# A change to a kernel

A Trainium2 kernel in raw Bass. Each change is traced through the code before it is run; then its result is given, and at the end why.

## The inputs

From the reference program:

~~~python
D_MODEL = 1024
BATCH = 1
SEQ = 256
DEPTH = 2
N_EVEN = (DEPTH + 1) // 2
N_ODD = DEPTH // 2
D_FF = 2816
N_MOD = 9
EPS = 1e-6
ATT_HEADS = 4
ATT_QK_DIM = 64
ATT_V_DIM = 2 * ATT_QK_DIM
QK_COLS = ATT_HEADS * 2 * ATT_QK_DIM
ATT_WIDTH = ATT_HEADS * ATT_V_DIM
Q_BLOCK = 128
POOL_WINDOWS = (2, 4, 8, 16)
POOL_GROUPS = len(POOL_WINDOWS)
POOL_WIDTH = D_MODEL // 2
POOL_GROUP_DIM = POOL_WIDTH // POOL_GROUPS
AB_IN_WIDTH = 2 * QK_COLS + ATT_WIDTH + POOL_WIDTH
MIX_WIDTH = ATT_WIDTH + POOL_WIDTH
CONV_WIDTH = D_MODEL
CONV_K = 3
DN_HEADS = 4
DN_HEAD_DIM = 128
DN_KEY_DIM = DN_HEADS * DN_HEAD_DIM
DN_VAL_DIM = DN_HEADS * DN_HEAD_DIM
DN_CONV = 4
DN_CHUNK = 64
CV_CHANNELS = 512
CV_KERNEL = 31
MLA_HEADS = 4
MLA_Q_LORA = 384
MLA_KV_LORA = 256
MLA_NOPE = 128
MLA_ROPE = 64
MLA_V = 128
ATTN_BLOCK = 128
ROPE_THETA = 10000.0
N_BRANCHES = 3
DEEPNORM_ALPHA = (2 * DEPTH) ** 0.25
DEEPNORM_BETA = (8 * DEPTH) ** -0.25
NORM_EPS = 1e-5
D_IN = sum(IN_SIZES)
def setup_inputs(seed=0):
    out = dict(first_inputs(seed))
    for name, value in second_inputs(seed + 1).items():
        if name != "x":
            out[name + "_2"] = value
    return out
def setup_inputs(seed=0):
    import zlib
    import numpy as np
    out = dict(_drawn_inputs(seed))
    spreads = {}
    factors = {'qk_norm_g': 3.956,
     'lambda_q1': 8.0,
     'lambda_q2': 2.885,
     'subln_g': 2.708,
     'b_gate_2': 8.0,
     'dn_a_log_2': 4.011,
     'dn_dt_bias_2': 3.927,
     'dn_norm_w_2': 8.0,
     'cv_glu_b_2': 8.0,
     'cv_dw_b_2': 8.0,
     'cv_ln_g_2': 8.0,
     'cv_ln_b_2': 8.0,
     'cv_b_pw2_2': 8.0,
     'mla_q_norm_w_2': 8.0,
     'mla_w_uq_2': 2.761,
     'mla_kv_norm_w_2': 8.0}
    for name, (base, spread) in spreads.items():
        noise = np.random.default_rng([zlib.crc32(name.encode()), seed]).standard_normal(out[name].shape)
        drawn = base * np.exp(spread * noise) if base else spread * noise
        out[name] = jnp.asarray(drawn.astype(out[name].dtype))
    for name, factor in factors.items():
        out[name] = (out[name] * factor).astype(out[name].dtype)
    return out
~~~

## The kernel

This version passes the check below. Parts that the changes do not touch are left out, as marked.

~~~python
import math
from contextlib import ExitStack
import concourse.bass as bass
from concourse import mybir
F32 = mybir.dt.float32
F32R = mybir.dt.float32r
BF16 = mybir.dt.bfloat16
I32 = mybir.dt.int32
ALU = mybir.AluOpType
ACT = mybir.ActivationFunctionType
AX = mybir.AxisListType.X
ds = bass.ds
P = 128
T = 256
TT = T // P
D = 1024
KT = D // P
DFF = 2816
PAIRS = DFF // 256
# ... lines 20 to 22 left out
QK_DIM = 64
A_EPS = 1e-6
# ... lines 25 to 35 left out
A_CHUNKS = 4 * FFN_CH + A0_CH + A1_CH
# ... lines 37 to 42 left out
MIX_MEM = 12288
def block_kernel(nc, a, out):
    keep = ExitStack()
    with keep:
        def sb(name, shape, dt=F32):
            return keep.enter_context(nc.sbuf_tensor(name, shape, dt))
        def sem(name):
            return keep.enter_context(nc.semaphore(name))
# ... lines 51 to 58 left out
        work = sb("work", [P, KT, T])
        silu_g = sb("silu_g", [P, 2 * T])
        hid = sb("hid", [P, 2 * T])
# ... lines 62 to 64 left out
        ones = sb("ones", [P, P])
        zeros = sb("zeros", [P, 512], BF16)
        diag = sb("diag", [P, 16, P])
        moment = sb("moment", [P, 32])
        rstd = sb("rstd", [P, 32])
        half_neg = sb("half_neg", [P, 32])
        cmask = sb("cmask", [P, T])
        small = sb("small", [P, 16])
        masked = sb("masked", [P, 2, 2, T])
        probs = sb("probs", [P, 2, 2, T])
        weights = sb("weights", [P, T])
# ... lines 76 to 80 left out
        mix_mem = sb("mix_mem", [P, MIX_MEM])
# ... lines 82 to 84 left out
        inv_freq = sb("inv_freq", [64, 3])
        cos_t = sb("cos_t", [64, T])
        sin_t = sb("sin_t", [64, T])
        cols1 = sb("cols1", [P, 106])
# ... lines 89 to 98 left out
        def flat(t):
            names = " ".join(f"d{i}" for i in range(len(t.shape) - 1))
            return t[:].rearrange(f"p {names} -> p ({names})") if len(t.shape) > 2 else t[:]
# ... lines 102 to 126 left out
        lam_prod = carve(2, parts=QK_DIM)
        lam = carve(4)
# ... lines 129 to 131 left out
        v_tok = carve(TT, 512)
        u_in = carve(4, T)
        win = [carve(4, T) for _ in range(2)]
# ... lines 135 to 140 stand in the diff
        qkv = carve(12, T)
# ... lines 142 to 150 left out
        z_act, glu = shaped(flat(masked), (4, T)), shaped(flat(probs), (4, T))
        conv = shaped(flat(diag)[:, 8 * P:16 * P], (4, T))
# ... lines 153 to 165 left out
        q_rope = shaped(flat(out_sb)[0:64, :], (HEADS, T))
        rot_q = shaped(flat(masked)[0:64, :], (HEADS, T))
        rot_k = weights[0:64, :]
        par = flat(out_sb)
        w_kr = shaped(par[:, 0:512], (KT, 64))
# ... lines 171 to 180 stand in the diff
        lo_ready = sem("lo_ready")
# ... lines 182 to 188 left out
        lam_exp = sem("lam_exp")
# ... lines 190 to 198 left out
        squares = sem("squares")
# ... lines 200 to 207 stand in the diff
        gate_read = sem("gate_read")
# ... lines 209 to 233 left out
        lam_done = sem("lam_done")
        lam_mm = sem("lam_mm")
# ... lines 236 to 240 left out
        lay_cols = sem("lay_cols")
# ... lines 242 to 281 left out
        rope_in = sem("rope_in")
        rope_sin = sem("rope_sin")
        rope_pow = sem("rope_pow")
        rope_conv = sem("rope_conv")
# ... lines 286 to 291 left out
        B0 = A_CHUNKS
# ... lines 293 to 308 left out
        def bc(ap, shape):
            return ap.broadcast_to(list(shape))
# ... lines 311 to 318 left out
        def call_x(l, j):
            return 7 + 3 * l + j
        def call_n(l, j):
            return 6 + 3 * l + j
# ... lines 323 to 333 left out
        CB_GATE, CB_GLU, CB_DW, CB_LNG, CB_LNB, CB_PW2, CB_QN, CB_KVN, CB_DN = 48, 72, 80, 84, 88, 92, 100, 103, 105
        block = keep.enter_context(nc.Block())
        @block.sync
        def _(sp):
# ... lines 338 to 352 left out
            def ffn(wg, wu, wd):
                load(cols_of(wg, 0), KT)
                load(cols_of(wu, 0), KT)
                def pair(i):
                    load(cols_of(wg, i * 256 + 256), KT)
                    load(cols_of(wu, i * 256 + 256), KT)
                    load(rows_of(wd, i), 2)
                base = at.turns
                pair(0)
                with sp.Fori(1, PAIRS - 1) as i:
                    at.turns = base + i - 1
                    pair(i)
                    at.n -= 3
                at.turns = base
                at.n += 3 * (PAIRS - 2)
                load(rows_of(wd, PAIRS - 1), 2)
# ... lines 369 to 432 left out
            sp.wait_ge(stored, 16 * TT)
        @block.gpsimd
        def _(pool):
# ... lines 436 to 466 left out
            for j, name in enumerate(("lambda_q1", "lambda_k1", "lambda_q2", "lambda_k2")):
                pool.dma_start(lam_in[:, j:j + 1], a[name].rearrange("o p -> p o")).then_inc(params2_in, 16)
            pool.dma_start(pool_w[:, :, :], a["pool_w"].rearrange("o g c d -> c (o g) d")).then_inc(params2_in, 16)
            def power(call, n, ready=moments, done=rstd_ready):
                pool.wait_ge(ready, call + 1)
# ... lines 472 to 477 stand in the diff
                    g.tensor_tensor(x_lo[:, k, :], whole[:, k, :], x_hi[:, k, :].bitcast(F32), ALU.subtract)\
                        .then_inc(x_lo_ready, 1)
            def ada_group(f):
                grp = group_of(f)
                if grp is None:
# ... lines 483 to 491 left out
            def windows():
                pool.wait_ge(evac, 8)
                for n, width in enumerate(WINDOWS):
# ... lines 495 to 497 left out
                    g.tensor_tensor(dst[:, n:4, half:T], src[:, n:4, half:T], src[:, n:4, 0:T - half], ALU.add)
                    g.tensor_copy(dst[:, n:4, 0:half], src[:, n:4, 0:half])
                    pool.drain()
                    g.tensor_tensor(inv_count[:, n, :], dst[:, n, :], inv_count[:, n, :], ALU.mult)
# ... lines 502 to 526 stand in the diff
            g.memset(rot[:], 0.0)
# ... lines 528 to 552 left out
            g.tensor_copy(inv_freq[:, 1:2], count_b[:])
            pool.drain()
            g.tensor_scalar(inv_freq[:, 1:2], inv_freq[:, 1:2], -1.0 / 32, None, ALU.mult)
            pool.drain()
# ... lines 557 to 562 stand in the diff
            with pool.Fori(0, 2) as l:
                pool.wait_ge(x_lo_ready, l * 24 + 56)
                for name, r0, n in (("ln1_g_2", 0, 8), ("ln1_b_2", 8, 8), ("ln2_g_2", 16, 8), ("ln2_b_2", 24, 8),
                                    ("ln3_g_2", 32, 8), ("ln3_b_2", 40, 8), ("b_gate_2", CB_GATE, 24),
                                    ("cv_glu_b_2", CB_GLU, 8), ("cv_dw_b_2", CB_DW, 4), ("cv_ln_g_2", CB_LNG, 4),
# ... lines 568 to 575 left out
                pool.dma_start(w_ab[:, :, :], w_in[:, :, C_AB:C_AB + 8]).then_inc(lay_small, 16)
# ... lines 577 to 583 stand in the diff
                for sh in range(TAPS):
                    j = TAPS - 1 - sh
                    if sh == 24:
                        head_power(call_h(l, 1), 8)
# ... lines 588 to 598 stand in the diff
                    if sh:
                        for t in (2, 3):
                            g.tensor_tensor(conv[:, t, sh:T], conv[:, t, sh:T], ptmp[:, t - 2, 0:T - sh], ALU.add)
# ... lines 602 to 606 left out
                pool.dma_start(ukv[:, :, :], a["mla_w_ukv_2"][ds(l, 1)].rearrange("o (k p) n -> p (o k) n", p=P))\
# ... lines 608 to 616 stand in the diff
            at = Place()
# ... lines 618 to 627 left out
            def cols_chunk(bank, vh, vl, kt=KT, n=256, waits=None, order=None, first=0):
# ... lines 629 to 632 left out
                for m in range(n // P):
                    dst = ps[:, bank + m // 2, T * (m % 2):T * (m % 2) + T]
                    for i, k in enumerate(order):
                        if m == 0 and waits is not None:
                            waits(i)
                        last = split_mm(dst, h[:, k, m * P:m * P + P], lw[:, k, m * P:m * P + P],
                                        vh[:, first + k, :], vl[:, first + k, :], i == 0, i == kt - 1)
# ... lines 640 to 646 stand in the diff
                lw = w_lo[s][:].rearrange("p (k n) -> p k n", k=2)
                for m in range(KT):
                    for k in range(2):
                        last = split_mm(acc(m), h[:, k, m * P:m * P + P], lw[:, k, m * P:m * P + P],
# ... lines 651 to 658 stand in the diff
                with pe.Fori(0, PAIRS - 1) as i:
                    at.turns = base + i
                    pe.wait_ge(gate_read, f * PAIRS + i + 1)
                    cols_chunk(0, x_hi, x_lo)
                    pe.wait_ge(hid_made, f * PAIRS + i + 1)
                    cols_chunk(1, x_hi, x_lo)
                    down_chunk(f, i)
                    at.n -= 3
                at.turns = base
                at.n += 3 * (PAIRS - 1)
# ... lines 669 to 675 stand in the diff
                for j in range(width):
                    for t in range(KT):
# ... lines 678 to 699 stand in the diff
                    for t in range(TT):
                        c = i * TT + t
                        last = pe.matmul(ps[:, bank, c:c + 1], src[:, i, t * P:t * P + P], ones[:, 0:1],
                                         start=True, stop=True)
                last.then_inc(hd_stats, 1)
            def head_rows(call, n, bank):
                pe.wait_ge(hd_diag, call + 1)
# ... lines 707 to 741 left out
            pe.wait_ge(x_in, 16 * TT)
            for m in range(KT):
                for t in range(TT):
# ... lines 745 to 753 stand in the diff
                    if j >= 3:
# ... lines 755 to 783 left out
                def score(h, b, bank):
                    for j in range(2):
                        part = slice(64 * j, 64 * j + 64)
# ... lines 787 to 797 left out
                order = [4, 5, 6, 7, 0, 1, 2, 3]
# ... lines 799 to 804 stand in the diff
                        pe.wait_ge(c_copied, j)
# ... lines 806 to 819 left out
                at.n += 9
# ... lines 821 to 840 stand in the diff
                evac0 = call_e(l, 0)
# ... lines 842 to 1013 left out
                branch(2, 0)
# ... lines 1015 to 1020 stand in the diff
                def turn_params():
                    pe.wait_ge(lay_rows, l * (17 * 16) + 17 * 16)
# ... lines 1023 to 1035 stand in the diff
                    last = pe.transpose(ps[:, 4 + 2 * t + m // 4, (m % 4) * P:(m % 4) * P + P],
# ... lines 1037 to 1040 left out
        def _(act):
# ... lines 1042 to 1051 left out
            def ahead(n):
                while at.n < min(n, limit[0]):
                    convert()
            def chunk_done(n):
                act.wait_ge(chunk_used, 3 * at.turns + (n + 1))
            def sq(n, call, b=None):
                for m in range(KT):
                    if b is not None and m % 2 == 0:
                        ahead(b + m // 2 + 3)
                    act.wait_ge(x_new, call * 8 + (m + 1))
                    f(work[:, m, :], x[:, m, :], ACT.Square).then_inc(squares, 1)
            def norm_out(n, shift, dst, gain=lambda k: 1.0):
                for k in range(KT):
                    act.wait_ge(scaled, n * 8 + (k + 1))
                    f(x_hi[:, k, :], work[:, k, :], ACT.Identity, bias=shift(k), scale=gain(k))
                    f(dst[:, k, :], work[:, k, :], ACT.Identity, bias=shift(k), scale=gain(k)).then_inc(x_hi_ready, 1)
            def ffn(b, call):
                def first_half(i, g):
                    chunk_done(g)
                    if not (isinstance(i, int) and i == 0):
                        act.wait_ge(hid_made, call * PAIRS + i)
                    f(silu_g[:], ps[:, 0, :], ACT.Silu).then_inc(gate_read, 1)
                def rounded(i):
                    act.wait_ge(hid_made, call * PAIRS + (i + 1))
                    f(hid_hi[:], hid[:].rearrange("p (k n) -> p k n", k=2), ACT.Copy).then_inc(hid_hi_ready, 1)
                ahead(b + 3)
                first_half(0, b)
                ahead(b + 5)
                rounded(0)
                base = at.turns
                with act.Fori(1, PAIRS - 1) as i:
                    at.turns = base + i - 1
                    first_half(i, b + 2)
                    convert()
                    convert()
                    chunk_done(b + 4)
                    rounded(i)
                    convert()
                    at.n -= 3
                at.turns = base
                at.n += 3 * (PAIRS - 2)
                last = b + 2 + 3 * (PAIRS - 2)
                first_half(PAIRS - 1, last)
                ahead(last + 5)
                chunk_done(last + 2)
                rounded(PAIRS - 1)
                ahead(last + 6)
# ... lines 1099 to 1129 left out
            def mix_a0(b):
# ... lines 1131 to 1146 left out
                for i in range(4):
                    src = ps[:, 2 + i // 2, T * (i % 2):T * (i % 2) + T]
                    col = a_cols[:, 49 + i:50 + i]
# ... lines 1150 to 1155 left out
            def mix_a1(b):
                for j in range(4):
# ... lines 1158 to 1160 left out
                        act.wait_ge(cx_read, j)
# ... lines 1162 to 1167 stand in the diff
            norm_out(0, shift_of(0), work)
            ffn(0, 0)
            sq(1, 1)
            act.wait_ge(mod_ready, 2)
            norm_out(1, shift_of(1), work)
            act.wait_ge(lam_mm, 1)
            f(lam[:, 1:3], ps[:, 2, 400:402], ACT.Exp).then_inc(lam_exp, 1)
            ahead(A_MIX[0] + 3)
            mix_a0(A_MIX[0])
            sq(2, 2, A_MIX[0] + 8)
            ahead(A_FFN[1] + 3)
            norm_out(2, shift_of(2), work)
            ffn(A_FFN[1], 1)
# ... lines 1181 to 1192 left out
            ffn(A_FFN[3], 3)
# ... lines 1194 to 1202 stand in the diff
                    return ps[:, g % 3, :]
# ... lines 1204 to 1224 left out
                for g in range(6):
# ... lines 1226 to 1234 left out
                    if g == 3:
                        act.wait_ge(ab_mm, l + 1)
                        f(ab[:], ps[:, 3, 0:16].rearrange("p (t n) -> p t n", t=TT), ACT.Copy).then_inc(ab_copied, 1)
                        act.wait_ge(kr_mm, l + 1)
                        f(k_rope[:], ps[0:64, 4, 0:T], ACT.Copy).then_inc(ab_copied, 1)
                    if g == 4:
# ... lines 1241 to 1243 left out
                        f(gl[:, 4, 0:4], head_par[:, 0, :], ACT.Exp).then_inc(ab_exp, 1)
# ... lines 1245 to 1294 left out
                f(work[:, 4:8, :], conv[:], ACT.Square).then_inc(hd_sq, 1)
# ... lines 1296 to 1322 left out
            with act.Fori(0, 2) as l:
# ... lines 1324 to 1326 left out
                col = lambda c0: (lambda k: cols1[:, c0 + k:c0 + k + 1])
                ffn(B0, l * 2 + 4)
                sq(call_n(l, 0), call_x(l, 0))
                act.wait_ge(lay_cols, l + 1)
# ... lines 1331 to 1343 left out
        def _(dve):
# ... lines 1345 to 1353 left out
            def ahead(n):
                while at.n < min(n, limit[0]):
                    convert()
# ... lines 1357 to 1360 left out
            def make_diag(n, done):
                v.tensor_tensor(diag[:, 0:n, :], bc(ident[:].unsqueeze(1), (P, n, P)),
                                bc(rstd[:, 0:n].unsqueeze(2), (P, n, P)), ALU.mult).then_inc(done, 1)
            def mean_moments(bank, n, eps, done):
                v.tensor_scalar(small[:, 0:4], ps[:, bank, 0:4], 1.0 / n, None, ALU.mult)
                dve.drain()
                v.tensor_tensor(small[:, 4:6], small[:, 2:4], small[:, 2:4], ALU.mult)
                dve.drain()
                v.tensor_tensor(small[:, 6:8], small[:, 0:2], small[:, 4:6], ALU.subtract)
                dve.drain()
                v.tensor_scalar(moment[:, 0:2], small[:, 6:8], 0.0, eps, ALU.max, ALU.add).then_inc(done, 1)
            def mean_scales():
                v.scalar_tensor_tensor(out=rstd[:, 2:4], in0=small[:, 2:4], scalar=-1.0, in1=rstd[:, 0:2],
                                       op0=ALU.mult, op1=ALU.mult)
# ... lines 1375 to 1400 stand in the diff
                    v.scalar_tensor_tensor(out=x[:, m, :], in0=acc(m), scalar=gate_col[:, n, m:m + 1], in1=x[:, m, :],
                                           op0=ALU.mult, op1=ALU.add).then_inc(x_new, 1)
            def residual_b(scale, call, last):
                for m in range(KT):
                    acc_done(call, m, last)
                    v.scalar_tensor_tensor(out=x[:, m, :], in0=x[:, m, :], scalar=scale, in1=acc(m),
                                           op0=ALU.mult, op1=ALU.add).then_inc(x_new, 1)
# ... lines 1408 to 1414 left out
            def ada_steps(grp, k, js):
# ... lines 1416 to 1418 left out
                for j in js:
# ... lines 1420 to 1428 left out
                    else:
                        v.scalar_tensor_tensor(out=ada_acc[:, j, :], in0=ada_raw[slot], scalar=ck,
                                               in1=ada_acc[:, j, :], op0=ALU.mult, op1=ALU.add).then_inc(ada_used, 1)
# ... lines 1432 to 1445 left out
            def ffn(b, call, grp=None):
                def made(i, g):
                    dve.drain()
                    dve.wait_ge(gate_read, call * PAIRS + (i + 1))
                    chunk_done(g + 1)
                    if not (isinstance(i, int) and i == 0):
                        dve.wait_ge(hid_hi_ready, call * PAIRS + i)
                    v.tensor_tensor(hid[:], silu_g[:], ps[:, 1, :], ALU.mult).then_inc(hid_made, 1)
                def rest(i):
                    dve.wait_ge(hid_hi_ready, call * PAIRS + (i + 1))
                    lo_of(hid_lo[:], hid[:].rearrange("p (k n) -> p k n", k=2), hid_hi[:]).then_inc(hid_lo_ready, 1)
# ... lines 1457 to 1498 left out
            def acc_done(call, m, last):
                if m in (0, 2, 4):
                    dve.wait_ge(acc_ready, call * 3 + (m // 2 + 1))
                elif m == 6:
                    chunk_done(last)
            def attention(item0, heads, scale):
# ... lines 1505 to 1519 left out
                def weight(it):
# ... lines 1521 to 1534 left out
                    v.scalar_tensor_tensor(out=weights[:, 0:n], in0=probs[:, par, 0, 0:n], scalar=recips[:, it, 0:1],
                                           in1=weights[:, 0:n], op0=ALU.mult, op1=ALU.add).then_inc(at_weights, 1)
# ... lines 1537 to 1541 left out
            def y_rest(count, whole, pair):
                dve.wait_ge(y_hi_ready, count)
                sl = slice(2 * pair, 2 * pair + 2)
                lo_of(y_lo[:, sl, :], whole[:, sl, :], y_hi[:, sl, :]).then_inc(y_lo_ready, 1)
            def head_scales(call, bank, n, inv, eps):
                dve.wait_ge(hd_stats, call + 1)
                v.tensor_scalar(moment[:, 0:n], ps[:, bank, 0:n], inv, eps, ALU.mult, ALU.add).then_inc(hd_moment, 1)
                dve.wait_ge(hd_rstd, call + 1)
# ... lines 1550 to 1582 left out
            def mix_a0(b):
                for j in range(8):
                    ahead(b + j + 3)
                    if j == 5:
                        head_scales(0, 4, 32, 1.0 / QK_DIM, A_EPS)
                        v.tensor_copy(bc_half[:].rearrange("p i (s n) -> p (i s) n", s=2),
                                      bc(rstd[:].unsqueeze(2), (P, 32, 64))).then_inc(hd_diag, 1)
                dve.wait_ge(lam_exp, 1)
# ... lines 1591 to 1606 left out
                for i in range(2):
                    v.scalar_tensor_tensor(
                        out=work[:, 2 * i:2 * i + 2, :], in0=out_sb[:, 2 * i:2 * i + 2, :], scalar=sub_gain[:, 0:1],
                        in1=ps[:, 6 + i, :].rearrange("p (k n) -> p k n", k=2), op0=ALU.mult, op1=ALU.mult)\
# ... lines 1611 to 1616 stand in the diff
                    op0=ALU.mult, op1=ALU.add).then_inc(x_new, 1)
            def mix_a1(b):
                for j in range(4):
# ... lines 1620 to 1626 left out
                    for tap in range(3):
                        for i in range(2):
                            t = 2 * j + i
                            col = a_cols[:, 53 + 8 * tap + t:54 + 8 * tap + t]
                            if tap == 0:
                                v.tensor_scalar(work[:, t, :], vpad[:, i, 0:T], col, None, ALU.mult)
                            else:
                                v.scalar_tensor_tensor(out=work[:, t, :], in0=vpad[:, i, tap:T + tap], scalar=col,
                                                       in1=work[:, t, :], op0=ALU.mult, op1=ALU.add)
# ... lines 1636 to 1638 left out
                    v.tensor_tensor(work[:, 2 * j:2 * j + 2, :], work[:, 2 * j:2 * j + 2, :],
# ... lines 1640 to 1645 stand in the diff
            norm_a(2)
            ffn(A_FFN[1], 1, 2)
            residual_a(2, 1, A_FFN[1] + FFN_CH - 1)
            norm_a(3)
            ffn(A_FFN[2], 2, 3)
# ... lines 1651 to 1654 left out
            residual_chunks(A_MIX[1] + 12, gated(4))
# ... lines 1656 to 1683 stand in the diff
                    dve.wait_ge(evac, call_e(l, g + 1))
                def log_decay():
                    dve.wait_ge(ab_exp, l + 1)
                    v.tensor_scalar(gl[:, 5, :], gl[:, 2, :], 2.0, None, ALU.add)
                    v.tensor_scalar(gl[:, 10, :], gl[:, 3, :], 1.0, None, ALU.add)
# ... lines 1689 to 1713 left out
                def taps(n):
                    for sh in range(tap_at[0], tap_at[0] + n):
                        j = TAPS - 1 - sh
                        for t in (0, 1):
                            wcol = cols3[:, 4 * j + t:4 * j + t + 1]
# ... lines 1719 to 1765 left out
                v.tensor_copy(diag[:, 8:16, :], bc(gl[:, 10, :].unsqueeze(2), (P, 8, P))).then_inc(g_ready, 1)
                ahead(n0 + 12)
                evacuated(9)
                v.tensor_tensor(glu[:, 0:2, :], glu[:, 0:2, :], sig[:], ALU.mult).then_inc(glu_ready, 1)
# ... lines 1770 to 1782 left out
                v.tensor_tensor(glu[:, 2:4, :], glu[:, 2:4, :], sig[:], ALU.mult).then_inc(glu_ready, 1)
# ... lines 1784 to 1802 left out
                for c in range(2):
                    col = gl[:, 8, 4:8] if c == 0 else gl[:, 7, 0:4]
# ... lines 1805 to 1837 left out
                for i in range(2):
                    sl = slice(2 * i, 2 * i + 2)
# ... lines 1840 to 1843 left out
                    v.tensor_tensor(work[:, sl, :], work[:, sl, :], z_act[:, sl, :], ALU.mult).then_inc(y_made, 1)
# ... lines 1845 to 1878 left out
                v.tensor_tensor(merged[:], merged[:], gate[:], ALU.add).then_inc(branch_free, 1)
# ... lines 1880 to 1882 left out
                v.tensor_scalar(moment[:, 2:4], ps[:, 3, 2:4], 1.0 / 256, B_EPS, ALU.mult, ALU.add).then_inc(hd_moment, 1)
# ... lines 1884 to 1901 left out
                v.tensor_tensor(k_rope[:], k_rope[:], rot_k, ALU.add).then_inc(rope_done, 1)
# ... lines 1903 to 1908 left out
                for i in range(5):
                    if i < 4:
                        sl = slice(2 * i, 2 * i + 2)
# ... lines 1912 to 1914 left out
                        v.tensor_tensor(merged[:, sl, :], merged[:, sl, :], gate[:, sl, :], ALU.add).then_inc(y_made, 1)
                    if i:
                        y_rest(call_y(l, 6 + i), merged, i - 1)
                residual_chunks(n0 + 35, lambda m: v.scalar_tensor_tensor(
                    out=x[:, m, :], in0=x[:, m, :], scalar=ALPHA, in1=acc(m), op0=ALU.mult, op1=ALU.add)
                    .then_inc(x_new, 1))
            with dve.Fori(0, 2) as l:
# ... lines 1922 to 1934 stand in the diff
                mix_b(l)
                norm_b(call_n(l, 1), B_EPS)
                ffn(B_FFN[1], l * 2 + 5)
# ... lines 1938 to 1955 left out
~~~

## The check

Each version is built for the chip and then run in the instruction-level simulator with its race detector on. The run must end, and the outputs must be finite and agree with the reference within bounds. A version can fail by a data race, a semaphore race, a deadlock, NaN or inf, wrong values, a read of memory that it has not written, or a refusal by the build. The simulator fills memory that was never written with NaN and refuses most reads of bytes that still belong to an earlier tile. The race detector takes semaphore waits and drains, with what follows from them, as order. Queue order serves between TensorE's matmuls and transposes, except in the row-tile case below; on another engine it does not order a compute instruction's write after an earlier compute instruction's read, whatever the distance. It also counts as data races, when nothing orders them, two engines on one PSUM bank and 32-partition quadrant, reads included; two matmuls from different row tiles of one tiling mode into one bank and quadrant; and two Pool instructions in which different Q7 cores both read or both write the same 16 partitions, the cores being counted from each operand's start partition. A wait on an engine's compute instruction covers its earlier compute instructions. Most reads of SBUF or PSUM bytes last written under another tensor's name are refused, padding included.

## Change 1, to the kernel above

~~~diff
--- before.py
+++ after.py
@@ -135,6 +135,7 @@
         count_i = carve(T).bitcast(I32)
         c_sb = carve(2, T)
         x_rows = shaped(flat(diag), (TT, D))
+        var_row, mean_row, square_row, rstd_row = (flat(diag)[:, T * i:T * i + T] for i in range(4))
         bc_half = diag
         carve = Carve()
         bmat = carve(8, P)
@@ -171,10 +172,10 @@
         w_ab = shaped(par[:, 512:576], (KT, 8))
         rows1, rows2, rows3 = par[0:106, 576:704], par[0:48, 704:832], par[0:124, 832:960]
         y_rows = shaped(flat(mix_mem)[:, 12288 - 2048:12288], (TT, D))
-        level_tmp = mix_mem[:, 0:P]
-        rope_k = mix_mem[0:64, P:P + T].bitcast(I32)
-        count_b = mix_mem[0:64, 3 * P:3 * P + 1].bitcast(I32)
-        pos_i = hid[0:64, 0:T].bitcast(I32)
+        level_tmp = weights[:, 0:P]
+        count_b = weights[0:64, P:P + 1].bitcast(I32)
+        pos_i, angle, turns_f = flat(masked)[0:64, 0:T].bitcast(I32), probs[0:64, 0, 0, :], probs[0:64, 0, 1, :]
+        rope_k = probs[0:64, 1, 0, :].bitcast(I32)
         ps = keep.enter_context(nc.psum_tensor("ps", [P, 8, 512], F32))
         landed = [sem(f"landed{i}") for i in range(RING)]
         hi_ready = sem("hi_ready")
@@ -200,8 +201,6 @@
         stats = sem("stats")
         moments = sem("moments")
         rstd_ready = sem("rstd_ready")
-        diag_ready = sem("diag_ready")
-        rows_ready = sem("rows_ready")
         scaled = sem("scaled")
         x_hi_ready = sem("x_hi_ready")
         x_lo_ready = sem("x_lo_ready")
@@ -472,6 +471,9 @@
                 g.tensor_tensor(rstd[:, 0:n], moment[:, 0:n], half_neg[:, 0:n], ALU.pow).then_inc(done, 1)
             def head_power(call, n):
                 power(call, n, hd_moment, hd_rstd)
+            def norm_power(n):
+                pool.wait_ge(moments, n + 1)
+                g.tensor_tensor(rstd_row, var_row, bc(half_neg[:, 0:1], (P, T)), ALU.pow).then_inc(rstd_ready, 1)
             def x_lo_parts(call, whole):
                 for k in range(KT):
                     pool.wait_ge(x_hi_ready, call * 8 + (k + 1))
@@ -502,25 +504,22 @@
                 pool.drain()
                 last = g.tensor_tensor(inv_count[:], inv_count[:], u_in[:], ALU.subtract)
                 last.then_inc(pooled, 1)
-            power(0, 2)
+            norm_power(0)
             x_lo_parts(0, work)
             ada_group(0)
-            power(1, 2)
+            norm_power(1)
             x_lo_parts(1, work)
             head_power(0, 32)
             windows()
             head_power(1, 8)
-            power(2, 2)
+            norm_power(2)
             x_lo_parts(2, work)
             ada_group(1)
-            power(3, 2)
+            norm_power(3)
             x_lo_parts(3, work)
             ada_group(2)
-            power(4, 2)
+            norm_power(4)
             x_lo_parts(4, work)
-            power(5, 2)
-            x_lo_parts(5, work)
-            x_lo_parts(6, x)
             pool.drain()
             g.memset(levels[:], 0.0)
             g.memset(tri[:], 1.0)
@@ -557,6 +556,9 @@
             g.tensor_tensor(inv_freq[:, 2:3], inv_freq[:, 0:1], inv_freq[:, 1:2], ALU.pow)
             pool.dma_start(pos_i, bc(a["positions_2"], (64, T))).then_inc(rope_in, 16)
             pool.drain().then_inc(rope_pow, 1)
+            norm_power(5)
+            x_lo_parts(5, work)
+            x_lo_parts(6, x)
             def vec(name, l):
                 w = a[name]
                 return w[ds(l, 1), :].rearrange("o (r p) -> (o r) p", p=P)
@@ -577,7 +579,7 @@
                 pool.dma_start(w_kr[:, :, :], w_in[:, :, C_KR:C_KR + 64]).then_inc(lay_small, 16)
                 pool.dma_start(head_par[:, 0, :], bc(a["dn_a_log_2"][ds(l, 1), :], (P, 4))).then_inc(lay_small, 16)
                 pool.dma_start(head_par[:, 1, :], bc(a["dn_dt_bias_2"][ds(l, 1), :], (P, 4))).then_inc(lay_small, 16)
-                power(call_n(l, 0), 2)
+                norm_power(call_n(l, 0))
                 x_lo_parts(call_x(l, 0), x)
                 head_power(call_h(l, 0), 16)
                 pool.wait_ge(glu_ready, l * 2 + 2)
@@ -588,11 +590,9 @@
                     for t in (2, 3):
                         wcol = cols3[:, 4 * j + t:4 * j + t + 1]
                         if sh == 0:
-                            if t == 2:
-                                g.tensor_copy(conv[:, 2:4, :], glu[:, 2:4, :])
-                                pool.drain()
-                            g.tensor_scalar(conv[:, t, :], conv[:, t, :], wcol,
-                                            cols1[:, CB_DW + t:CB_DW + t + 1], ALU.mult, ALU.add)
+                            g.tensor_tensor(conv[:, t, :], glu[:, t, :], bc(wcol, (P, T)), ALU.mult)
+                            pool.drain()
+                            g.tensor_scalar(conv[:, t, :], conv[:, t, :], cols1[:, CB_DW + t:CB_DW + t + 1], None, ALU.add)
                         else:
                             g.tensor_scalar(ptmp[:, t - 2, 0:T - sh], glu[:, t, 0:T - sh], wcol, None, ALU.mult)
                     pool.drain()
@@ -608,9 +608,9 @@
                     .then_inc(mla_w, 16)
                 head_power(call_h(l, 2), 2)
                 head_power(call_h(l, 3), 4)
-                power(call_n(l, 1), 2)
+                norm_power(call_n(l, 1))
                 x_lo_parts(call_x(l, 1), x)
-                power(call_n(l, 2), 2)
+                norm_power(call_n(l, 2))
                 x_lo_parts(call_x(l, 2), x)
         @block.tensor
         def _(pe):
@@ -640,7 +640,20 @@
                 used(last)
             def x_waits(call):
                 return lambda k: pe.wait_ge(x_lo_ready, call * 8 + (k + 1))
-            def down_chunk(call, i, last_pair=False):
+            def norm_stats(n, with_mean, tiles):
+                for m in tiles:
+                    pe.wait_ge(squares, n * 8 + (m + 1))
+                    if with_mean:
+                        pe.matmul(ps[:, 3, 0:T], ones[:], x[:, m, :], start=(m == 0), stop=(m == KT - 1),
+                                  skip_group_check=True)
+                    last = pe.matmul(ps[:, 2, 0:T], ones[:], work[:, m, :], start=(m == 0), stop=(m == KT - 1),
+                                     skip_group_check=True)
+                    if m == KT - 1:
+                        last.then_inc(stats, 1)
+            def clear_sums():
+                for b in range(4, 8):
+                    pe.matmul(ps[:, b, :], zeros[:, 0:P], zeros[:], start=True, stop=True, skip_group_check=True)
+            def down_chunk(call, i, last_pair=False, norm_n=None, with_mean=False):
                 s = take()
                 pe.wait_ge(hid_lo_ready, call * PAIRS + i + 1)
                 h = w_hi[s][:].rearrange("p (k n) -> p k n", k=2)
@@ -651,8 +664,10 @@
                                         hid_hi[:, k, :], hid_lo[:, k, :], False, False)
                     if last_pair and m in (1, 3, 5):
                         last.then_inc(acc_ready, 1)
+                    if norm_n is not None and m in (3, 5):
+                        norm_stats(norm_n, with_mean, (m - 3, m - 2))
                 used(last)
-            def ffn(f, call, before_last=None):
+            def ffn(f, call, norm_n, with_mean=False, before_last=None):
                 cols_chunk(0, x_hi, x_lo, waits=x_waits(call))
                 cols_chunk(1, x_hi, x_lo)
                 base = at.turns
@@ -669,7 +684,7 @@
                 pe.wait_ge(hid_made, f * PAIRS + PAIRS)
                 if before_last:
                     before_last()
-                down_chunk(f, PAIRS - 1, True)
+                down_chunk(f, PAIRS - 1, True, norm_n, with_mean)
             def mod_sums(grp):
                 width, unit0 = GROUPS[grp][1], GROUPS[grp][2]
                 pe.wait_ge(ada_used, unit0 + 8 * width)
@@ -678,22 +693,6 @@
                         last = pe.matmul(ps[:, 1, j * KT + t:j * KT + t + 1], ada_acc[:, j, t * P:t * P + P],
                                          ones[:, 0:1], start=True, stop=True)
                 last.then_inc(mod_summed, 1)
-            def norm(n, call, with_mean, then_ffn=True):
-                for m in range(KT):
-                    pe.wait_ge(squares, n * 8 + (m + 1))
-                    for t in range(TT):
-                        last = pe.matmul(ps[:, 2, t:t + 1], work[:, m, t * P:t * P + P], ones[:, 0:1],
-                                         start=(m == 0 and t == 0), stop=(m == KT - 1), skip_group_check=True)
-                        if with_mean:
-                            last = pe.matmul(ps[:, 2, 2 + t:3 + t], x[:, m, t * P:t * P + P], ones[:, 0:1],
-                                             start=False, stop=(m == KT - 1), skip_group_check=True)
-                last.then_inc(stats, 1)
-                if then_ffn:
-                    for b in range(4, 8):
-                        pe.matmul(ps[:, b, :], zeros[:, 0:P], zeros[:], start=True, stop=True, skip_group_check=True)
-                pe.wait_ge(diag_ready, n + 1)
-                w = (2 if with_mean else 1) * TT
-                pe.matmul(ps[:, 3, 0:w * P], ones[:], diag[:, 0:w, :], start=True, stop=True).then_inc(rows_ready, 1)
             def head_sums(tiles, src, bank, ready, value):
                 pe.wait_ge(ready, value)
                 for i in range(tiles):
@@ -745,9 +744,10 @@
                     last = pe.transpose(acc(m)[:, t * P:t * P + P], x_rows[:, t, m * P:m * P + P], ident[:])
                 last.then_inc(x_turned, 1)
             mod_sums(0)
-            norm(0, 0, False)
-            ffn(0, 0, lambda: mod_sums(1))
-            norm(1, 1, False, False)
+            norm_stats(0, False, range(KT))
+            clear_sums()
+            ffn(0, 0, 1, False, lambda: mod_sums(1))
+            norm_stats(1, False, range(4, KT))
             def mix_a0():
                 for j in range(8):
                     bank = j % 3
@@ -799,6 +799,8 @@
                 for j in range(4):
                     cols_chunk(4 + j, y_hi, y_lo, order=order,
                                waits=(lambda i: pe.wait_ge(y_lo_ready, i // 2 + 1)) if j == 0 else None)
+                    if j:
+                        norm_stats(2, False, (2 * j - 2, 2 * j - 1))
             def mix_a1():
                 def turn(j, first):
                     if not first:
@@ -821,20 +823,24 @@
                 for j in range(4):
                     cols_chunk(4 + j, y_hi, y_lo,
                                waits=(lambda i: pe.wait_ge(y_lo_ready, 4 + i // 2 + 1)) if j == 0 else None)
+                    if j:
+                        norm_stats(5, False, (2 * j - 2, 2 * j - 1))
             pe.wait_ge(lam_done, 1)
             pe.matmul(ps[:, 2, 400:402], ones[0:64, :], lam_prod[:], start=True, stop=True).then_inc(lam_mm, 1)
             mix_a0()
-            norm(2, 2, False)
-            ffn(1, 2, lambda: mod_sums(2))
-            norm(3, 3, False)
-            ffn(2, 3, lambda: mod_sums(3))
-            norm(4, 4, False, False)
+            norm_stats(2, False, (6, 7))
+            clear_sums()
+            ffn(1, 2, 3, False, lambda: mod_sums(2))
+            norm_stats(3, False, range(4, KT))
+            clear_sums()
+            ffn(2, 3, 4, False, lambda: mod_sums(3))
+            norm_stats(4, False, range(4, KT))
             mix_a1()
-            norm(5, 5, False)
-            ffn(3, 5)
+            norm_stats(5, False, (6, 7))
+            clear_sums()
+            ffn(3, 5, None)
             pe.wait_ge(x_new, 6 * 8 + 8)
-            for b in range(4, 8):
-                pe.matmul(ps[:, b, :], zeros[:, 0:P], zeros[:], start=True, stop=True, skip_group_check=True)
+            clear_sums()
             assert at.n == A_CHUNKS
             def mix_b(l):
                 x_c = call_x(l, 0)
@@ -1015,6 +1021,8 @@
                 for j in range(4):
                     cols_chunk(4 + j, y_hi, y_lo,
                                waits=(lambda i: pe.wait_ge(y_lo_ready, call_y(l, 6) + i // 2 + 1)) if j == 0 else None)
+                    if j:
+                        norm_stats(call_n(l, 1), True, (2 * j - 2, 2 * j - 1))
             with pe.Fori(0, 2) as l:
                 at.turns = l * LAYER_TURNS
                 at.n = B0
@@ -1023,13 +1031,15 @@
                     pe.transpose(ps[:, 2, 0:106], rows1[:], ident[0:106, 0:106])
                     pe.transpose(ps[:, 2, 128:176], rows2[:], ident[0:48, 0:48])
                     pe.transpose(ps[:, 2, 256:380], rows3[:], ident[0:124, 0:124]).then_inc(lay_turned, 1)
-                ffn(l * 2 + 4, l * 3 + 6, turn_params)
-                pe.wait_ge(lay_cols, l + 1)
-                norm(call_n(l, 0), call_x(l, 0), True, False)
+                turn_params()
+                ffn(l * 2 + 4, l * 3 + 6, call_n(l, 0), True, lambda: pe.wait_ge(lay_cols, l + 1))
+                norm_stats(call_n(l, 0), True, range(4, KT))
                 mix_b(l)
-                norm(call_n(l, 1), call_x(l, 1), True)
-                ffn(l * 2 + 5, call_x(l, 1))
-                norm(call_n(l, 2), call_x(l, 2), True)
+                norm_stats(call_n(l, 1), True, (6, 7))
+                clear_sums()
+                ffn(l * 2 + 5, call_x(l, 1), call_n(l, 2), True)
+                norm_stats(call_n(l, 2), True, range(4, KT))
+                clear_sums()
             pe.wait_ge(x_lo_ready, 13 * 8)
             for t in range(TT):
                 for m in range(KT):
@@ -1162,6 +1172,10 @@
                     f(c_sb[:], ps[:, 0, :].rearrange("p (k n) -> p k n", k=2), ACT.Copy).then_inc(c_copied, 1)
                     ahead(n + 6)
                     y_round(4, 2 + j + 1, work, j)
+                    if j == 2:
+                        act.wait_ge(rope_conv, 1)
+                        f(sin_t[:], angle, ACT.Sin)
+                        f(cos_t[:], angle, ACT.Sin, scale=0.5).then_inc(rope_sin, 1)
             sq(0, 0)
             act.wait_ge(mod_ready, 1)
             ahead(3)
@@ -1194,9 +1208,6 @@
             for k in range(KT):
                 act.wait_ge(x_new, 6 * 8 + k + 1)
                 f(x_hi[:, k, :], x[:, k, :], ACT.Copy).then_inc(x_hi_ready, 1)
-            act.wait_ge(rope_conv, 1)
-            f(sin_t[:], silu_g[0:64, 0:T], ACT.Sin)
-            f(cos_t[:], silu_g[0:64, 0:T], ACT.Sin, scale=0.5).then_inc(rope_sin, 1)
             def mix_b(l):
                 n0 = B_MIX
                 def bank(g):
@@ -1375,26 +1386,33 @@
                 dve.drain()
             def norm_a(n):
                 dve.wait_ge(stats, n + 1)
-                v.tensor_scalar(moment[:, 0:2], ps[:, 2, 0:2], 1.0 / D, A_EPS, ALU.mult, ALU.add).then_inc(moments, 1)
+                v.tensor_scalar(var_row, ps[:, 2, 0:T], 1.0 / D, A_EPS, ALU.mult, ALU.add).then_inc(moments, 1)
                 dve.wait_ge(rstd_ready, n + 1)
-                make_diag(2, diag_ready)
-                dve.wait_ge(rows_ready, n + 1)
                 for k in range(KT):
                     v.scalar_tensor_tensor(out=work[:, k, :], in0=x[:, k, :], scalar=norm_col[:, n, k:k + 1],
-                                           in1=ps[:, 3, 0:T], op0=ALU.mult, op1=ALU.mult).then_inc(scaled, 1)
+                                           in1=rstd_row, op0=ALU.mult, op1=ALU.mult).then_inc(scaled, 1)
             def norm_b(n, eps):
                 dve.wait_ge(stats, n + 1)
-                mean_moments(2, D, eps, moments)
+                v.tensor_scalar(mean_row, ps[:, 3, 0:T], -1.0 / D, None, ALU.mult)
+                dve.drain()
+                v.tensor_tensor(square_row, mean_row, mean_row, ALU.mult)
+                dve.drain()
+                v.scalar_tensor_tensor(out=var_row, in0=ps[:, 2, 0:T], scalar=1.0 / D, in1=square_row,
+                                       op0=ALU.mult, op1=ALU.subtract)
+                dve.drain()
+                v.tensor_scalar(var_row, var_row, 0.0, eps, ALU.max, ALU.add).then_inc(moments, 1)
+                pairs = [slice(2 * i, 2 * i + 2) for i in range(4)]
+                for sl in pairs[:2]:
+                    v.tensor_tensor(work[:, sl, :], x[:, sl, :], bc(mean_row.unsqueeze(1), (P, 2, T)), ALU.add)
+                dve.drain()
                 dve.wait_ge(rstd_ready, n + 1)
-                mean_scales()
-                make_diag(4, diag_ready)
-                dve.wait_ge(rows_ready, n + 1)
-                for i in range(4):
-                    sl = slice(2 * i, 2 * i + 2)
-                    v.tensor_tensor(work[:, sl, :], x[:, sl, :], bc(ps[:, 3, 0:T].unsqueeze(1), (P, 2, T)), ALU.mult)
+                for i, sl in enumerate(pairs):
+                    v.tensor_tensor(work[:, sl, :], work[:, sl, :], bc(rstd_row.unsqueeze(1), (P, 2, T)), ALU.mult)\
+                        .then_inc(scaled, 2)
+                    if i < 2:
+                        v.tensor_tensor(work[:, pairs[i + 2], :], x[:, pairs[i + 2], :],
+                                        bc(mean_row.unsqueeze(1), (P, 2, T)), ALU.add)
                     dve.drain()
-                    v.tensor_tensor(work[:, sl, :], work[:, sl, :], bc(ps[:, 3, T:2 * T].unsqueeze(1), (P, 2, T)),
-                                    ALU.add).then_inc(scaled, 2)
             def residual_a(n, call, last):
                 for m in range(KT):
                     acc_done(call, m, last)
@@ -1611,6 +1629,29 @@
                         .then_inc(y_made, 1)
                 for i in range(2):
                     y_rest(i + 3, work, i)
+            def rope_angles():
+                dve.wait_ge(rope_pow, 1)
+                dve.wait_ge(rope_in, 16)
+                v.tensor_copy(angle, pos_i)
+                dve.drain()
+                v.tensor_scalar(angle, angle, inv_freq[:, 2:3], None, ALU.mult)
+                dve.drain()
+                v.tensor_scalar(rope_k[:], angle, 1.0 / (2 * math.pi), None, ALU.mult)
+                dve.drain()
+                v.tensor_copy(turns_f, rope_k[:])
+                two_pi = 2 * math.pi
+                part1 = 6.28125
+                part2 = round((two_pi - part1) * 2 ** 21) / 2 ** 21
+                for part in (part1, part2, two_pi - part1 - part2):
+                    dve.drain()
+                    v.scalar_tensor_tensor(out=angle, in0=turns_f, scalar=-part, in1=angle, op0=ALU.mult, op1=ALU.add)
+                dve.drain()
+                v.tensor_scalar(angle, angle, 3.1415925, -3.1415925, ALU.min, ALU.max).then_inc(rope_conv, 1)
+            def rope_cosines():
+                dve.wait_ge(rope_sin, 1)
+                v.tensor_tensor(cos_t[:], cos_t[:], cos_t[:], ALU.mult)
+                dve.drain()
+                v.tensor_scalar(cos_t[:], cos_t[:], -2.0, 1.0, ALU.mult, ALU.add)
             def gated(n):
                 return lambda m: v.scalar_tensor_tensor(
                     out=x[:, m, :], in0=acc(m), scalar=gate_col[:, n, m:m + 1], in1=x[:, m, :],
@@ -1640,6 +1681,10 @@
                                     ps[:, 2, :].rearrange("p (k n) -> p k n", k=2), ALU.mult).then_inc(y_made, 1)
                     ahead(n + 6)
                     y_rest(4 + j + 1, work, j)
+                    if j == 2:
+                        rope_angles()
+                    elif j == 3:
+                        rope_cosines()
             ahead(A_MIX[0] + 3)
             mix_a0(A_MIX[0])
             residual_chunks(A_MIX[0] + 8, gated(1))
@@ -1656,28 +1701,6 @@
             norm_a(5)
             ffn(A_FFN[3], 3)
             residual_a(5, 3, A_FFN[3] + FFN_CH - 1)
-            angle, turns_f = silu_g[0:64, 0:T], hid[0:64, T:2 * T]
-            dve.wait_ge(rope_pow, 1)
-            dve.wait_ge(rope_in, 16)
-            v.tensor_copy(angle, pos_i)
-            dve.drain()
-            v.tensor_scalar(angle, angle, inv_freq[:, 2:3], None, ALU.mult)
-            dve.drain()
-            v.tensor_scalar(rope_k[:], angle, 1.0 / (2 * math.pi), None, ALU.mult)
-            dve.drain()
-            v.tensor_copy(turns_f, rope_k[:])
-            two_pi = 2 * math.pi
-            part1 = 6.28125
-            part2 = round((two_pi - part1) * 2 ** 21) / 2 ** 21
-            for part in (part1, part2, two_pi - part1 - part2):
-                dve.drain()
-                v.scalar_tensor_tensor(out=angle, in0=turns_f, scalar=-part, in1=angle, op0=ALU.mult, op1=ALU.add)
-            dve.drain()
-            v.tensor_scalar(angle, angle, 3.1415925, -3.1415925, ALU.min, ALU.max).then_inc(rope_conv, 1)
-            dve.wait_ge(rope_sin, 1)
-            v.tensor_tensor(cos_t[:], cos_t[:], cos_t[:], ALU.mult)
-            dve.drain()
-            v.tensor_scalar(cos_t[:], cos_t[:], -2.0, 1.0, ALU.mult, ALU.add)
             def mix_b(l):
                 n0 = B_MIX
                 def evacuated(g):
@@ -1922,13 +1945,13 @@
                 at.turns = l * LAYER_TURNS
                 at.n = B0
                 limit[0] = B0 + B_LAYER_CH
-                col = lambda c0: (lambda k: cols1[:, c0 + k:c0 + k + 1])
-                ffn(B0, l * 2 + 4)
+                ahead(B0 + 3)
                 dve.wait_ge(lay_turned, l + 1)
                 v.tensor_copy(cols1[:], ps[:, 2, 0:106])
                 v.tensor_copy(cols2[:], ps[:, 2, 128:176])
                 v.tensor_copy(cols3[:], ps[:, 2, 256:380])
                 dve.drain().then_inc(lay_cols, 1)
+                ffn(B0, l * 2 + 4)
                 residual_b(2 * ALPHA, l * 2 + 4, B_FFN[0] + FFN_CH - 1)
                 norm_b(call_n(l, 0), 4 * B_EPS)
                 ahead(B_MIX + 3)
~~~

### Trace

1. Hunks in order.
- Rows: `var_row`, `mean_row`, `square_row`, `rstd_row` occupy columns 0..1023 of `diag`.
- Rope scratch: `level_tmp` and `count_b` move to `weights`, `pos_i` to `masked`, and `angle`, `turns_f`, `rope_k` to `probs`.
- Semaphores `diag_ready` and `rows_ready` go.
- Pool: `norm_power` writes `rstd_row`. The constants and rope setup move ahead of norm 5. The `sh == 0` conv step becomes multiply, drain, add.
- PE: `norm_stats` sums over a ones matrix into bank 2 (squares) and bank 3 (mean). It is interleaved in the last `down_chunk` and the output chunks. `clear_sums` is factored out, and `turn_params` runs before the ffn.
- ACT: the Sin calls move into `mix_a1`, j == 2.
- DVE: `norm_a` and `norm_b` use rows, the rope work moves into `mix_a1`, and the `cols1..3` copies come before the ffn.

2. Row space. `diag` is [P, 16, 128], 2048 columns. The rows end at 1024 and `conv` starts at `8 * P` = 1024, so they do not overlap. `x_rows` and `bc_half` do overlap the rows. DVE first writes `var_row` after `stats`, which follows `squares`, which follows `x_new` for all eight tiles. A wait on an engine's compute instruction covers its earlier compute instructions, so the earlier DVE, ACT and PE uses are done. Pool reads `var_row` after `moments`, and DVE reads `rstd_row` after `rstd_ready`. The next `rstd_row` write waits for the next `moments`, behind the DVE reads. Closed.

3. Does the ones matmul give the right statistic? The stationary operand is [128,128] ones and the moving operand `work[:, m, :]` is [128,256]. The output is [128,256] fp32, 1 KiB in one bank, with every partition holding the column sum. `start=(m == 0)` clears bank 2 or bank 3, and each group has its own bank. `clear_sums` opens banks 4..7, and the Trainium skill's PSUM page limits a clear to one bank. Nothing else clears bank 2 between trips. Closed.

4. Does the interleaving deadlock? In `down_chunk`, m = 1 increments `acc_ready`. DVE makes x tiles 0 and 1, ACT squares them, and at m = 3 PE waits for `squares` n*8+1 and n*8+2. At m = 5 it waits for tiles 2 and 3, which need `acc_ready` from m = 3. Tile 6 needs `chunk_done(last)`, but the sums before that chunk ends stop at tile 3.
ACT reaches `sq(1, 1)` after `ahead(last + 6)`. With last = b+29, chunk b+34 is converted. The `ahead(b + 3)`, `chunk_done(b)`, `ahead(b + 5)` pattern shows three slots, so this needs chunk b+31, not the stalled b+32. Closed for the printed callers.

5. Output chunks. At j = 1 the sums need tiles 0 and 1, made from chunk 0. `sq(2, 2, A_MIX[0] + 8)` asks `ahead(+11)` at m = 0, needing chunk +7, then `ahead(+12)` at m = 2, needing +8. At j = 3 tiles 4 and 5 need `ahead(+13)`, thus +9. PE has released all of these. The final (6,7) follow chunk j = 3. Closed.

6. Could banks 2 and 3 still be read when a sum starts? Every `norm_stats` follows `squares`, and behind it `x_new`, so earlier ACT and DVE reads are complete. DVE residuals meanwhile touch banks 4..7 only. `clear_sums` follows the wait for the eighth square, or after `ffn(3, 5, None)` the wait for `x_new` 6 * 8 + 8, so all acc reads are done. In the layer loop, bank 2 also holds the turned parameters, and the `before_last` wait on `lay_cols` precedes the first sum. Closed.

7. `turn_params` for l = 1 writes bank 2 just after norm `call_n(0, 2)`, which DVE reads there. Is that ordered? It waits for `lay_rows` of 544, whose last loads Pool issues after `x_lo_ready` ≥ 80. Count 80 ends call 9, the call of that norm, so the DVE bank reads and the ACT gain reads of `cols1` are behind it. For l = 0 the count is 56, call 6. DVE does `ahead(B0 + 3)` before its copies, so PE is not starved of chunks while DVE waits for `lay_turned`. Closed.

8. The old `norm` made PE wait on `diag_ready`, which followed the DVE read of bank 2. That wait is gone. After `norm_stats(1, False, range(4, KT))` PE does `pe.wait_ge(lam_done, 1)` and writes `ps[:, 2, 400:402]`. DVE reads `ps[:, 2, 0:T]` in `norm_a(1)`, the same bank and quadrants. Order then depends on `lam_done` being raised after that read. The lines that raise it are left out. The matching ACT step, `act.wait_ge(lam_mm, 1)`, comes after `norm_out(1, ...)`. This remains open: a bank conflict if the increment precedes `norm_a(1)`, safe if it follows. A cleared bit there would not spoil values, since the data stay.

9. Other successors of a norm: the printed ffn calls begin in bank 0 behind `x_waits`. `x_lo_ready` follows `scaled`, thus the DVE bank reads. The starts of `mix_a1` and `mix_b` are left out.

10. `norm_b` arithmetic. `mean_row` = -sum/1024, its square is drained, and `var_row` = sumsq/1024 − square, clamped, plus eps. The `scalar_tensor_tensor` takes one PSUM input, which is legal. Pairs 0 and 1 are centred, then drained. Trip 0 scales pair 0 and centres pair 2, then drains. Trip 1 does pairs 1 and 3. Trips 2 and 3 scale the rest. Four increments of 2 give 8, matching `n * 8 + (k + 1)`. ACT writing x tile 0 in place follows the read that centred it. Closed.

11. Pool `pow` takes `var_row` and `half_neg[:, 0:1]` broadcast to (P, 256), SBUF only, on all partitions; legal. The conv step computes glu·w, drains, adds the bias, and the later `pool.drain()` precedes the taps. It writes `conv` after `glu_ready`, as needed. Closed.

12. Rope scratch. Pool and its DMA write `weights` and `masked` after `x_lo_parts(4, work)`, behind norm 4 and so behind the first attention. `rope_angles` waits for `rope_pow` and `rope_in` before reading `inv_freq` and `pos_i`, and writes `angle`, `turns_f`, `rope_k` before their reads. Each moved name is a view of one tensor: `weights`, `masked` or `probs`. Whether `levels`, `tri` or `rot` share memory with `mix_a1` is in left-out lines.

13. Is there a cycle in rope? DVE finishes `y_rest` for j = 2, then raises `rope_conv`. ACT has done `y_round` for j = 2, waits, runs both Sin calls and raises `rope_sin`. DVE waits for it after `y_rest` of j = 3, which needs ACT's j = 3 round, issued later but without waiting on DVE's cosines. Pool's printed setup needs only norm 4, so norm 5 can follow. Closed. cos = 1 − 2·sin²(angle/2) is unchanged.

14. Weighing. The printed lines show no certain failure. The riskiest new access is PE writing bank 2 columns 400:402 after norm 1 without the removed wait. Only `pe.wait_ge(lam_done, 1)` can close it, and its producer is unseen. The other bank reuse after a norm traced above closes by `squares`, by `x_lo_ready` or by `lay_rows`. A pass is forecast, with a bank race the main alternative.

Verdict before the run: it passes the check (chance of passing: 66 in 100).

### Result

The version failed with a data race.

~~~text
PsumBankConflict: PSUM bank conflict (core 0): DVE READ(ps) and the earlier PE WRITE(ps) both use PSUM bank 2, partitions 0-31, and nothing orders them: the earlier instruction is PE instruction #1688 and engine DVE is only synchronized with PE instructions through #1687.
Prior Instruction I-2115 :  PE Matmult wait:S[lam_done]>=1 out=[dt.float32@ps_set+1424:[[4096, 128], [1, 2]]] in=[dt.float32@mix_mem_set+12137:[[12288, 64], [1, 2]], dt.float32@ones_set:[[128, 64], [1, 128]]] start_tensor_calc=True stop_tensor_calc=True tile_size=(64, 128) tile_position=(0, 0)  update:S[lam_mm]++1
Current Instruction I-9920 : DVE TensorScalarPtr wait:S[stats]>=2 out=[dt.float32@diag_set:[[2048, 128], [1, 256]]] in=[dt.float32@ps_set+1024:[[4096, 128], [1, 256]], 0.0009765625, 0.000001] op0=AluOpType.mult reverse0=False op1=AluOpType.add reverse1=False apply_transpose=False is_tensor_scalar_addr=False is_scalar_tensor_tensor=False is_tensor_tensor_scan=False negate_second_output=False  update:S[moments]++1
Prior Instruction Traceback:
  File 
~~~

## Trying a fix

Step 8 found it: PE's matmul into `ps[:, 2, 400:402]` (`ps_set+1424`, after `lam_done` ≥ 1) meets DVE's bank 2 read in `norm_a(1)` (`stats` ≥ 2, `ps_set+1024`). PE must wait for that read; its own increment brings `moments` to 2.

~~~diff
--- before.py
+++ after.py
@@ -827,4 +827,5 @@
                         norm_stats(5, False, (2 * j - 2, 2 * j - 1))
             pe.wait_ge(lam_done, 1)
+            pe.wait_ge(moments, 2)
             pe.matmul(ps[:, 2, 400:402], ones[0:64, :], lam_prod[:], start=True, stop=True).then_inc(lam_mm, 1)
             mix_a0()
~~~

`norm_a(1)` raises `moments` from its only bank 2 read, so the matmul follows it. That read needs `stats` = 2, which PE has already issued, so no cycle appears. Later `moments` increments follow the counted ones on DVE. The other bank reuses after a norm that the trace closed are behind `x_lo_ready`, `squares` or `lay_rows`. The remaining risk is a second fault in the left-out starts of `mix_a1` and `mix_b` or in the moved rope setup; a pass is more likely. Chance of passing: 74 in 100.

The patched version passed the check.

The run confirms that the one added wait clears the conflict and that no second fault hid behind it; the patched version was not run on a chip. The wait cures the fault. It gives up the freedom of the lambda matmul to start before the read in `norm_a(1)`, and keeps the whole change. `pe.wait_ge(rstd_ready, 2)` there would also cover the read, but later.

## Why change 1 failed

The rule, in the Trainium skill's PSUM page, goes by bank and quadrant, not by column. The page reports `PSUM_COLLISION`, with wrong data for colliding reads, so a run on the chip could raise that error and give wrong values when the accesses overlap in time. Before the change, `pe.wait_ge(diag_ready, n + 1)` in `norm(1, 1, False, False)` put the DVE read ahead of the lambda matmul.

The trace in hindsight. Step 8 found the exact pair but left it open; step 14 then forecast a pass. That rested on the unseen raiser of `lam_done` coming after `norm_a(1)`. The printed code gave no support for it: `lam_prod` likely depends only on the lambda parameters, loaded through `params2_in`, and nothing printed ties it to norm 1. That ACT waits for `lam_mm` after `norm_out(1, ...)` orders ACT's read, not PE's write. The lines that raise `lam_done` are still not printed; the run of change 1 shows that the wait for it does not put the DVE read first. An unprotected same-bank write directly after the `stats` increment deserved the greater weight.

Step 6 holds for what it asks: waiting for `squares` orders earlier reads before a sum starts. It says nothing of the DVE read of that sum against the next PE write. Step 8's remark that a cleared bit would not spoil values holds for the bits alone; a colliding read can return wrong data.

Step 14 was right that the other bank reuse it named is closed: the patched version passed with nothing added there.

To carry over. When a change deletes a handshake such as `diag_ready`, list every later PE write to the PSUM bank and quadrants whose reader it ordered, whatever the columns. Each must stand behind a wait on PE that follows that read, or go to another bank or quadrant; one such wait also covers the PE writes after it.
